# A change to a kernel

A Trainium2 kernel in raw Bass. Each change is traced through the code before it is run; then its result is given, and at the end why.

## The inputs

From the reference program:

~~~python
D_MODEL = 1024
BATCH = 1
SEQ = 1024
DEPTH = 1
N_HEADS = 8
N_KV_HEADS = 2
HEAD_DIM = 64
ATTN_WIDTH = N_HEADS * HEAD_DIM
CONV_CH = D_MODEL - ATTN_WIDTH
N_IDX_HEADS = 8
IDX_DIM = 64
TOPK_MAX = 256
CONV_K = 31
D_FF = 4 * D_MODEL
ROPE_THETA = 500000.0
Q_BLOCK = 128
EPS = 1e-6
SPLITS = (ATTN_WIDTH, N_KV_HEADS * HEAD_DIM, N_KV_HEADS * HEAD_DIM,
          N_IDX_HEADS * IDX_DIM, IDX_DIM, N_IDX_HEADS, 2 * CONV_CH)
D_IN = ATTN_WIDTH + 4 * N_KV_HEADS * HEAD_DIM // 2 + N_IDX_HEADS * IDX_DIM + IDX_DIM + N_IDX_HEADS + 2 * CONV_CH
CHUNK = 64
MIX_WIDTH = D_MODEL
POOL_WIDTH = D_MODEL // 2
POOL_GROUPS = 4
POOL_GROUP_DIM = POOL_WIDTH // POOL_GROUPS
POOL_WINDOWS = (2, 4, 8, 16)
GDN_WIDTH = MIX_WIDTH - POOL_WIDTH
GDN_HEADS = 4
GDN_HEAD_DIM = GDN_WIDTH // GDN_HEADS
CONV_WIDTH = 4
D_FF_2 = 4 * D_MODEL
IN_WIDTH = POOL_WIDTH + 4 * GDN_WIDTH + 2 * GDN_HEADS
_drawn_inputs = setup_inputs
def setup_inputs(seed=0):
    out = dict(first_inputs(seed))
    for name, value in second_inputs(seed + 1).items():
        if name != "x":
            out[name + "_2"] = value
    return out
def setup_inputs(seed=0):
    import zlib
    import numpy as np
    out = dict(_drawn_inputs(seed))
    spreads = {}
    factors = {'b_ada': 3.071,
     'g_mix': 8.0,
     'conv_b': 30.944,
     'conv_norm_g': 23.09,
     'conv_norm_b': 43.07,
     'g_mlp': 5.419,
     'norm_mix_2': 3.5,
     'gdn_norm_2': 22.654,
     'norm_mlp_2': 11.621,
     'norm_final_2': 7.854,
     'pool_scale_2': 3.428}
    for name, (base, spread) in spreads.items():
        noise = np.random.default_rng([zlib.crc32(name.encode()), seed]).standard_normal(out[name].shape)
        drawn = base * np.exp(spread * noise) if base else spread * noise
        out[name] = __import__('jax').numpy.asarray(drawn.astype(out[name].dtype))
    for name, factor in factors.items():
        out[name] = (out[name] * factor).astype(out[name].dtype)
    return out
~~~

## The kernel

This version passes the check below. Parts that the changes do not touch are left out, as marked.

~~~python
import math
from contextlib import ExitStack
import numpy as np
import concourse.bass as bass
from concourse import mybir
ACT = mybir.ActivationFunctionType
ALU = mybir.AluOpType
F32 = mybir.dt.float32
F32R = mybir.dt.float32r
BF16 = mybir.dt.bfloat16
I32 = mybir.dt.int32
I16 = mybir.dt.int16
U16 = mybir.dt.uint16
S = 1024
D = 1024
KT = 8
# ... lines 17 to 47 left out
class Queue:
    def __init__(self, sem):
        self.sem = sem
        self.ops = []
# ... lines 52 to 58 stand in the diff
class Slot:
    def __init__(self, sem):
        self.sem = sem
# ... lines 62 to 66 left out
        self.last = [[] for _ in range(n)]
    def take(self):
        while not self.idle:
            yield lambda: self.idle
        k = min(self.idle, key=lambda k: ended(self.last[k]))
        self.idle.remove(k)
        return k
    def give(self, k, *last):
        self.last[k] = flat(last)
        self.idle.append(k)
def ended(after):
# ... lines 78 to 84 stand in the diff
            live.remove(t)
    def start(t):
# ... lines 87 to 105 stand in the diff
    out = []
    for a in after:
        if a is None:
            continue
        if isinstance(a, list) or (isinstance(a, tuple) and isinstance(a[0], (list, tuple))):
            out += flat(a)
        else:
            out.append(a)
    return out
def program(nc, A, out, dump=None):
    ctx = ExitStack()
    with ctx:
        sem = lambda name: ctx.enter_context(nc.semaphore(name))
        PE, AC, DV, PO, SP = (Queue(sem(n)) for n in ("s_pe", "s_act", "s_dve", "s_pool", "s_sp"))
        base = (nc.sbuf_base + 31) // 32 * 32
        KB = 1024
        def at(name, kb, shape, dt=F32):
            return nc.alloc_sbuf_tensor_at(name, shape, dt, offset=base + int(kb * KB))
        ps = ctx.enter_context(nc.psum_tensor("ps", [128, 4096], F32))
        def size(a):
            return math.prod(a.shape[1:])
        def small_type(a):
# ... lines 128 to 134 stand in the diff
                return q.put(lambda e: e.tensor_scalar(o, i, s1, None, op0), flat(after), us)
            return q.put(lambda e: e.tensor_scalar(o, i, s1, s2, op0, op1), flat(after), us)
        def tt(q, o, a, b, op, *after):
            us = 0.06 + size(o) * (0.165 if op == ALU.pow else 0.00225 if q is PO else 0.00105)
            return q.put(lambda e: e.tensor_tensor(o, a, b, op), flat(after), us)
        def stt(q, o, a, s, b, op0, op1, *after):
            return q.put(lambda e: e.scalar_tensor_tensor(out=o, in0=a, scalar=s, in1=b, op0=op0, op1=op1), flat(after),
                         0.06 + 0.00105 * size(o))
        def ttr(q, o, a, b, init, op0, op1, acc, *after):
            return q.put(lambda e: e.tensor_tensor_reduce(o, a, b, 1.0, init, op0, op1, acc), flat(after), 0.1 + 0.00105 * size(o))
        def cp(q, o, i, *after):
            return q.put(lambda e: e.tensor_copy(o, i), flat(after), 0.06 + 0.00105 * size(o))
        def act(o, i, f, *after, **kw):
            us = 0.2 + 0.00075 * size(o) + (0.2 if "accum_out" in kw else 0.0)
            return AC.put(lambda e: e.activation(o, i, f, **kw), flat(after), us)
        def mm(o, w, x, start, stop, *after):
            us = max(size(x), 64) * (0.00042 if x.dtype == F32R else 0.00168)
            return PE.put(lambda e: e.matmul(o, w, x, start=start, stop=stop), flat(after), us)
        def tr(o, i, idn, *after):
# ... lines 154 to 160 stand in the diff
        bus = [0.0]
        def memset(q, o, v, *after):
            return q.put(lambda e: e.memset(o, v), flat(after), 0.06 + 0.0003 * size(o))
        def bank(b, n=1):
            return ps[:, 512 * b:512 * (b + n)]
        vec = at("vec", 0, [128, NVEC])
        cst = at("cst", 1.25, [128, CST2_AT])
        ones = at("ones", 3, [128, 128])
        small = at("small", 3.5, [128, 256])
        WRAW, WHL, HH, Z = 5, 13, 45, 109
        raw = [at(f"raw{i}", WRAW + 4 * i, [128, 8, 128]) for i in range(2)]
        whl = [at(f"whl{i}", WHL + 8 * i, [128, 2, 8, 128], F32R) for i in range(4)]
        Hhi = at("Hhi", HH, [128, 8, 1024], F32R)
        Hlo = at("Hlo", HH + 32, [128, 8, 1024], F32R)
        def v(name, j=0, n=1):
            a = VEC[name][0] + j
            return vec[:, a:a + n]
        def c(name):
            a, n = CST[name]
            return cst[:, a:a + n]
        small_at = [0]
        def sm(n):
            a = small_at[0]
            small_at[0] += n
            assert small_at[0] <= 256
            return small[:, a:a + n]
        ident = c("ident")
        mod = sm(48)
        d_vec, d_cst, d_c, d_pos = (Slot(sem(n)) for n in ("d_vec", "d_cst", "d_c", "d_pos"))
        d_x = [Slot(sem(f"d_x{i}")) for i in range(8)]
        d_ada = [Slot(sem(f"d_ada{i}")) for i in range(4)]
        d_raw = [Slot(sem(f"d_raw{i}")) for i in range(2)]
        d_out = Slot(sem("d_out"))
        pairs = Buffers(4)
        class Weights:
            def __init__(self):
                self.n = len(STREAM)
                self.loaded = []
                self.split = []
# ... lines 200 to 205 stand in the diff
                if N_P2 <= i < N_O2:
# ... lines 207 to 213 stand in the diff
                for i in range(len(self.split), min(n, self.n)):
# ... lines 215 to 223 left out
            def get(self, i):
                s = whl[self.slot(i)]
                return s[:, 0], s[:, 1], self.split[i]
            def free(self, i, tok):
                self.freed[i] = tok
        W = Weights()
# ... lines 230 to 248 left out
        def gemm(*args):
            return finish(gemm_steps(*args))
# ... lines 251 to 267 left out
        X = at("X", Z, [128, 8, 1024])
        xn = [at(f"xn{i}", Z + 33 + 4 * i, [128, 1024]) for i in range(2)]
        bc0 = at("bc0", Z + 41, [128, 1024])
# ... lines 271 to 287 stand in the diff
        def columns(o, src, first, last, *after, blocks=range(8)):
            tok = None
            for n, b in enumerate(blocks):
                tok = mm(o[:, 128 * n:128 * (n + 1)], src[:, 128 * b:128 * (b + 1)], ones[:, :],
                         first and n % 4 == 0, last and n % 4 == 3, *(after if n == 0 else []))
            return tok
# ... lines 294 to 305 stand in the diff
        ada_in = {}
        t_mod = {}
        def load_ada(j):
            s = ada_n[0] % 4
            ada_n[0] += 1
            ada_in[j] = (ada[s], s, dma(ada[s][:, :], A["ada"][j], d_ada[s], ada_free[s]))
        def modulation(j, silu_c, *after):
            buf, s, t = ada_in[j]
# ... lines 314 to 366 stand in the diff
        a1 = ts(DV, ang[:, :], ang[:, :], LIM, -LIM, ALU.min, ALU.max, a1)
# ... lines 368 to 371 left out
        qi = at("qi", Z, [128, 4, 768])
        KHi, KLi = (at(n, Z + 16 + 4 * i, [128, 1024], F32R) for i, n in enumerate(("KHi", "KLi")))
        acc = [at(f"acc{i}", Z + 24 + 4 * i, [128, 1024]) for i in range(2)]
        q = at("q", Z, [128, 4, 1024])
        KH = [at(f"KH{g}", Z + 16 + 8 * g, [128, 1024], F32R) for g in range(2)]
# ... lines 377 to 384 stand in the diff
        lok = at("lok", Z + 60.75, [128, NKEY], U16)
# ... lines 386 to 392 stand in the diff
# ... lines 393 to 395 left out
        rots, accs = Buffers(3), Buffers(2)
# ... lines 397 to 413 stand in the diff
# ... lines 414 to 421 left out
# ... lines 422 to 430 stand in the diff
        def index_keys(p, t):
# ... lines 432 to 452 left out
        pads = [memset(PO, glu[j][:, 0:32], 0.0, xfree) for j in range(4)]
# ... lines 454 to 458 left out
        def gate(j, p, t):
# ... lines 460 to 464 left out
# ... lines 465 to 518 stand in the diff
            old = [done["scores"], [t_key[i] for i in t_key]]
            r, rd = yield from rope(kf, bank(2 * p, 2), 0, t, old)
# ... lines 521 to 542 left out
        def query(n, p, t):
            yield lambda: len(t_k) == 2 and t_v
            r, rd = yield from rope(q[:, n, :], bank(2 * p, 2), 0, t, t_k, t_v)
# ... lines 546 to 552 stand in the diff
                p = yield from pairs.take()
# ... lines 554 to 560 stand in the diff
# ... lines 561 to 585 left out
        def scores():
# ... lines 587 to 592 left out
            for i in (7, 6, 5, 4, 3, 2):
# ... lines 594 to 607 left out
                for h in range(8):
# ... lines 609 to 615 left out
                    wait.append((h, act(o[:, 0:n], o[:, 0:n], ACT.Relu, m, scale=0.125), p))
# ... lines 617 to 621 left out
                    if h == 3 and i > 2:
# ... lines 623 to 629 stand in the diff
        Tt, cnt, dlt, need, thr, PA, PB, lack = (sm(6) for _ in range(8))
# ... lines 631 to 636 stand in the diff
            part = lambda a: a[:, c0:c1]
# ... lines 638 to 640 left out
            if signs:
                p = yield from pairs.take()
# ... lines 643 to 665 stand in the diff
                t_junk[0] = act(bank(2 * p, 2)[:, 0:n], span(src, i), ACT.Sign, tok, keys[i], t_junk[0], bias=col(Tt, i), accum_out=col(cnt, i))
                return t_junk[0]
# ... lines 668 to 679 stand in the diff
                return tok
            def start(first, *after):
                return memset(DV, part(Tt), 0.5 - first if signs else first, *after)
# ... lines 683 to 706 left out
            for i in tiles:
# ... lines 708 to 710 left out
                e, s = (rot[r][:, 512 * k:512 * (k + 1)].bitcast(U16)[:, 0:n] for k in range(2))
# ... lines 712 to 719 stand in the diff
                a = stt(DV, g, span(lok, i), col(PB, i), g, ALU.is_le, ALU.mult, a)
# ... lines 721 to 725 left out
        def attention():
# ... lines 727 to 861 left out
            pairs.give(Op, o_free)
# ... lines 863 to 875 stand in the diff
                a = tt(DV, lsum[:, :], lsum[:, :], yv[j][:, :], ALU.add, a)
# ... lines 877 to 890 left out
# ... lines 891 to 898 stand in the diff
            pairs.give(p, t)
            for j in range(4):
                yield AC, [t[j]]
# ... lines 902 to 909 stand in the diff
            lo = tt(PO if j % 2 else DV, Hlo[:, 4 + j, :], yv[j][:, :], Hhi[:, 4 + j, :].bitcast(F32), ALU.subtract, t_cv["hi", j], t_att)
            t_mix.append([t_cv["hi", j], lo])
        conv_all = [y_tok[j] for j in range(4)]
        W.held[2] = [pt for pt in (t_att, jnk_free)]
        W.held[3] = [conv_all, t_mix, t_att]
        W.upto(N_O1 + 2)
        XT = at("XT", Z, [128, 8, 1024])
# ... lines 917 to 924 left out
        def modulations():
            loaded = 0
            for n, j in enumerate(mods):
                while loaded < min(32, n + (3 if n < 21 else 2)):
                    s = place(loaded)
                    ada_in[mods[loaded]] = ada[s], s, dma(ada[s][:, :], A["ada"][mods[loaded]], d_ada[s], ada_free[s])
                    loaded += 1
                yield DV, [ada_in[j][2], t_cs2]
                modulation(j, cs2, t_cs2)
        sqs = [at(f"sqs{i}", Z + 48.5 + 4 * i, [128, 1024]) for i in range(2)]
        ssum = at("ssum", Z + 56.5, [128, 1024])
        def square_sums(acc_, sq, *after):
            last = {0: [], 1: []}
            def add(i, hf, tok):
# ... lines 939 to 941 left out
                if n:
# ... lines 943 to 956 stand in the diff
            for hf in range(2):
                sl = slice(512 * hf, 512 * hf + 512)
                for i in range(8):
# ... lines 960 to 963 left out
                    for k in range(8):
                        yield PE, [t_in[k], free[p]]
                        for m, (w, x) in enumerate(((hi, Hhi), (hi, Hlo), (lo, Hhi))):
                            t = mm(bank(2 * p), w[:, k], x[:, k, sl], k == 0 and m == 0, k == 7 and m == 2, t_in[k], split, free[p])
# ... lines 968 to 974 stand in the diff
            a = stt(DV, XT[:, i, sl], bank(2 * p), mod[:, 16 + i:17 + i], XT[:, i, sl], ALU.mult, ALU.add, t, t_xt[i], t_mod[16 + i])
# ... lines 976 to 982 stand in the diff
        xm_free = [t_att] * 4
        def norm1(hf):
# ... lines 985 to 991 stand in the diff
# ... lines 992 to 1010 left out
        def mlp(n0, t_in, start, t_res, scale, drain, cap, by_half):
# ... lines 1012 to 1057 left out
            def down(g):
# ... lines 1059 to 1062 left out
                for sl in HALVES if g == 15 and by_half else (slice(0, 1024),):
                    for d in range(8):
# ... lines 1065 to 1077 left out
                        a = drain(d, sl, o, t, t_res[d], g == 15)
# ... lines 1079 to 1089 left out
            for hf in range(2):
# ... lines 1091 to 1097 stand in the diff
                        yield lambda: scale is None or len(scale) == 2
                        p = yield from pairs.take()
# ... lines 1100 to 1106 stand in the diff
        def main1():
            yield from output(N_O1, t_in1, lambda i: 16 + i in t_mod, drain1, t_half)
            yield lambda: len(t_x1) == 16
            t_res.extend([t_x1[d, 0], t_x1[d, 1]] for d in range(8))
            yield from mlp(N_M1, t_h2, lambda: [t_h2[hf][k] for hf in range(2) for k in range(8)] + list(t_x1.values()) + [t_sq1[0], t_sq1[1]],
                           t_res, None, drain_mlp1, N_P2 + 2, False)
# ... lines 1113 to 1123 left out
        d_sp = [Slot(sem(f"d_sp{i}")) for i in range(8)]
        t_in2, t_spill, sq_tok, t_gg = [], [], [], []
        def next_rows(d, a):
# ... lines 1127 to 1137 left out
                               ts(DV, s2[:, :], sqa[0][:, :], gf2[:, 0:1], 0.0, ALU.mult, ALU.add, q_, t_gg)])
# ... lines 1139 to 1145 stand in the diff
            return both, [both[h // 2][:, h % 2] for h in range(4)]
# ... lines 1147 to 1153 stand in the diff
        gpad = at("gpad", 4.5, [128, 128])
        W2 = WHL + 16
# ... lines 1156 to 1158 left out
        scr = [at(f"scr{i}", Z + kb if kb > 50 else W2 + kb, [128, 4, 128])
               for i, kb in enumerate((9.9375, 11.9375, 13.9375, 84, 90, 92))]
# ... lines 1161 to 1165 left out
        d_cst2, d_wpool = Slot(sem("d_cst2")), Slot(sem("d_wpool"))
# ... lines 1167 to 1173 left out
        tok = {}
# ... lines 1175 to 1287 left out
        SILUZ = [at(f"siluz{j}", Z + 4 * j, [128, 1024]) for j in range(4)]
# ... lines 1289 to 1319 left out
        r1, r2, r3 = sm(8), sm(8), sm(8)
        def norms2():
# ... lines 1322 to 1329 left out
            bank_done(s_2, a)
# ... lines 1331 to 1337 stand in the diff
        def stream():
# ... lines 1339 to 1384 left out
        def delta(p):
            heads = (2 * p, 2 * p + 1)
            pend = []
            def rest_of(it, h, g, gc, t_d, t_qk):
                DT = scr[0] if it % 2 == 0 else scr[2]
# ... lines 1390 to 1402 left out
            for h in heads:
                for g in range(2):
                    DT = scr[0] if it % 2 == 0 else scr[2]
# ... lines 1406 to 1599 left out
        for h in range(4):
# ... lines 1601 to 1609 stand in the diff
# ... lines 1610 to 1614 left out
        W.held[2] = W.held[3] = [pair_end[1], tok["scr"], tok["gemm"], [tok["pout", g] for g in range(4)], tok["xread"]]
        sqt = [at(f"sqt{i}", Z + 85 + 4 * i, [128, 1024]) for i in range(2)]
        ssum2 = at("ssum2", Z + 93, [128, 1024])
        t_x3all = [t_x3[i] for i in range(8)]
        add2, t_sq2 = square_sums(ssum2, sqt, tok["scr"], t_rbc, t_x3all)
# ... lines 1620 to 1626 stand in the diff
# ... lines 1627 to 1629 left out
        def split4(hf):
            sl = HALVES[hf]
            for i in range(8):
                yield lambda: hf in t_half2 and (i, hf) in t_x4
                yield AC, [t_x4[i, hf], t_half2[hf]]
                hi = act(Hhi[:, i, sl], XT[:, i, sl], ACT.Copy, t_x4[i, hf], t_half2[hf], scale=v("norm_mlp_2", i))
                yield DV, [hi]
                lo = stt(DV, Hlo[:, i, sl], XT[:, i, sl], v("norm_mlp_2", i), Hhi[:, i, sl].bitcast(F32), ALU.mult, ALU.subtract, hi)
                t_h4[hf][i] = [hi, lo]
        def norm4():
            t = t_bc4
# ... lines 1641 to 1647 stand in the diff
            scale2.extend([bc4[:, :], t])
# ... lines 1649 to 1655 left out
        ssum3 = at("ssum3", Z + 93, [128, 1024])
        add3, t_sq3 = square_sums(ssum3, sqt, t_bc4)
        def main2():
            yield from output(N_O2, [t_mix2[k] for k in range(8)], lambda i: True, drain2, t_half2)
            yield lambda: len(t_x4) == 16
            t_res2.extend([t_x4[d, 0], t_x4[d, 1]] for d in range(8))
            yield from mlp(N_M2, t_h4, lambda: [t_h4[hf][k] for hf in range(2) for k in range(8)] + [t_sq2[0], t_sq2[1], t_bc4],
                           t_res2, scale2, drain_mlp2, N_M2 + 64, True)
        def last_norm(hf):
# ... lines 1665 to 1678 stand in the diff
                tail.append((dst, ap))
# ... lines 1680 to 1684 left out
        for q in queues:
            for _, after in q.ops:
                for who, n in after:
                    if isinstance(who, Queue):
                        needed.setdefault(who.sem.name, set()).add(n)
        rank = {k: {n: r + 1 for r, n in enumerate(sorted(s))} for k, s in needed.items()}
        def emit(q, e):
            seen = {}
            mine = rank.get(q.sem.name, {})
            for n, (fn, after) in enumerate(q.ops):
                for who, m in after:
                    val = rank[who.sem.name][m] if isinstance(who, Queue) else m
                    if seen.get(who.sem.name, 0) < val:
# ... lines 1698 to 1721 left out
    def put(name, a):
        at, n = CST[name]
        k[:, at:at + n] = a
# ... lines 1725 to 1742 left out
def layout(inp):
# ... lines 1744 to 1762 left out
    w1 = g["w_in"][0]
    qc, kc, vc, qic = w1[:, 0:512], w1[:, 512:640], w1[:, 640:768], w1[:, 768:1280]
# ... lines 1765 to 1771 stand in the diff
# ... lines 1772 to 1794 left out
def kernel(**inputs):
# ... lines 1796 to 1799 left out
    A = {n: nc.dram_tensor(n, a.shape, mybir.dt.from_np(a.dtype), kind="ExternalInput").ap() for n, a in arrays.items()}
    A["spill"] = nc.dram_tensor("spill", (8, 128, 1024), F32).ap()
# ... lines 1802 to 1806 left out
~~~

## The check

Each version is built for the chip and then run in the instruction-level simulator with its race detector on. The run must end, and the outputs must be finite and agree with the reference within bounds. A version can fail by a data race, a semaphore race, a deadlock, NaN or inf, wrong values, a read of memory that it has not written, or a refusal by the build. The simulator fills memory that was never written with NaN and refuses most reads of bytes that still belong to an earlier tile.

## Change 1, to the kernel above

~~~diff
--- before.py
+++ after.py
@@ -52,7 +52,7 @@
         self.at = 0.0
         self.ends = []
     def put(self, fn, after, us=0.1):
-        self.at = max(self.at, ended(after) + 0.06) + us
+        self.at = max(self.at, ended(after) + 0.13) + us
         self.ops.append((fn, after))
         self.ends.append(self.at)
         return (self, len(self.ops) - 1)
@@ -78,7 +78,8 @@
     return max([who.ends[n] for who, n in flat(after)], default=0.0)
 def together(threads, fresh):
     live = []
-    def step(t):
+    def step(n):
+        t = live[n]
         try:
             t[2] = next(t[0])
         except StopIteration:
@@ -87,19 +88,20 @@
         if callable(t[2]):
             return -1.0 if t[2]() else math.inf
         q, after = t[2]
-        return max(q.at, ended(after)) + t[1]
+        return max(q.at, ended(after))
     threads = list(threads)
     while threads or live:
-        for g, bias in threads:
-            live.append([g, bias, None])
-            step(live[-1])
+        for g, rank in threads:
+            live.append([g, rank, None])
+            step(len(live) - 1)
         threads = fresh[:]
         fresh.clear()
         if threads or not live:
             continue
-        t = min(live, key=start)
-        assert start(t) < math.inf
-        step(t)
+        starts = [start(t) for t in live]
+        first = min(starts)
+        assert first < math.inf
+        step(min((t[1], s, n) for n, (t, s) in enumerate(zip(live, starts)) if s <= first + 0.2)[2])
         threads += fresh
         fresh.clear()
 def flat(after):
@@ -128,7 +130,7 @@
             return a.dtype in (BF16, I16, U16)
         def ts(q, o, i, s1, s2, op0, op1, *after, acc=None):
             n = size(o)
-            us = 0.06 + n * (0.0011 if q is PO else 0.00055)
+            us = 0.06 + n * (0.0011 if q is PO or i.name == "ps" else 0.00055)
             if acc is not None:
                 return q.put(lambda e: e.tensor_scalar(o, i, s1, s2, op0, op1, accum_out=acc), flat(after), us + 0.13)
             if op1 is None:
@@ -154,7 +156,7 @@
             return PE.put(lambda e: e.transpose(o, i, idn), flat(after), 0.11)
         def dma(o, i, slot, *after):
             slot.n += 16
-            t = SP.put(lambda e: e.dma_start(o, i).then_inc(slot.sem, 16), flat(after), 0.05)
+            t = SP.put(lambda e: e.dma_start(o, i).then_inc(slot.sem, 16), flat(after), 0.45)
             bus[0] = max(bus[0], SP.ends[t[1]]) + 128 * size(o) * 4 / 3.5e5
             slot.ends[slot.n] = bus[0] + 2.0
             return (slot, slot.n)
@@ -200,6 +202,7 @@
                 self.freed = {}
                 self.held = [None] * 4
                 self.user = [None] * 4
+                self.limit = 4
             def slot(self, i):
                 if i < N_O1:
                     return i if i < 4 else (i - 4) % 2
@@ -207,7 +210,7 @@
                     return (i - N_P2) % 2
                 return (i - N_O1) % 4 if i < N_P2 else (i - N_O2) % 4
             def load(self, n):
-                for i in range(len(self.loaded), min(n, self.n)):
+                for i in range(len(self.loaded), min(n, self.limit)):
                     self.loaded.append(dma(raw[i % 2][:, :, :], A["w"][STREAM[i]], d_raw[i % 2],
                                            self.split[i - 2] if i >= 2 else None))
             def upto(self, n):
@@ -271,17 +274,16 @@
         cs = at("cs", Z + 45, [128, 1024])
         ada = [at(f"ada{i}", Z + 49 + 4 * i, [128, 1024]) for i in range(4)]
         sq = [at(f"sq{i}", Z + 65 + 4 * i, [128, 1024]) for i in range(2)]
-        dg = at("dg", Z + 33, [128, 8, 128])
+        xsq = at("xsq", Z + 89, [128, 1024])
         cosT = at("cosT", Z + 81, [128, 1024])
         sinT = at("sinT", Z + 85, [128, 1024])
         rt = [at(f"rt{i}", Z + 89 + 4 * i, [128, 1024]) for i in range(2)]
         posi = at("posi", Z + 77, [128, 1024], I32)
         ang = at("ang", Z + 73, [128, 1024])
         t_x = [dma(X[:, i, :], A["x"][i], d_x[i]) for i in range(8)]
+        t_c = dma(cs[:, :], A["c"].to_broadcast([128, 1024]), d_c)
         t_vec = dma(vec[:, :], A["vec"], d_vec)
         t_cst = dma(cst[:, :], A["cst"][:, 0:CST2_AT], d_cst)
-        a = dma(cs[:, :], A["c"].to_broadcast([128, 1024]), d_c)
-        t_cs = act(cs[:, :], cs[:, :], ACT.Silu, a)
         t_ones = memset(DV, ones[:, :], 1.0)
         mhalf = sm(8)
         t_mhalf = memset(PO, mhalf, -0.5)
@@ -294,12 +296,11 @@
         def rstd_columns(o, ss, n, *after):
             a = ts(DV, o, ss, 1.0 / n, EPS, ALU.mult, ALU.add, *after)
             return tt(PO, o, o, mhalf[:, 0:o.shape[1]], ALU.pow, a, t_mhalf)
-        def broadcast(o, diag, col, *after):
+        def broadcast(o, col, *after):
             n = col.shape[1]
-            a = tt(DV, diag[:, 0:n, :], ident.unsqueeze(1).to_broadcast([128, n, 128]),
-                   col.unsqueeze(2).to_broadcast([128, n, 128]), ALU.mult, *after)
-            for b in range(0, n, 4):
-                t = mm(o[:, 128 * b:128 * b + 512], ones[:, :], diag[:, b:b + 4, :], True, True, a)
+            for b in range(n):
+                t = mm(o[:, 128 * b:128 * b + 128], col[:, b:b + 1].to_broadcast([128, 128]), ident, b % 4 == 0, b % 4 == 3 or b == n - 1,
+                       *([t_cst, *after] if b == 0 else []))
             return t
         ada_n = [0]
         ada_free = [None] * 4
@@ -314,53 +315,64 @@
             b = ttr(DV, buf[:, :], buf[:, :], silu_c[:, :], v("b_ada", j), ALU.mult, ALU.add, mod[:, j:j + 1], t, t_vec, *after)
             ada_free[s] = b
             t_mod[j] = b
-        t_col = []
-        for i in range(8):
-            a = act(sq[i % 2][:, :], X[:, i, :], ACT.Square, t_x[i], t_col[i - 2] if i >= 2 else None)
-            t_col.append(columns(bank(0, 2), sq[i % 2], i == 0, i == 7, a, t_ones))
         load_ada(8)
         load_ada(0)
         W.load(2)
         load_ada(9)
         load_ada(1)
         t_pos = dma(posi[:, :], A["pos"].to_broadcast([128, 1024]), d_pos)
+        t_s = [None]
+        for i in range(8):
+            a = act(sq[i % 2][:, :] if i else xsq[:, :], X[:, i, :], ACT.Square, t_x[i], t_s[i - 1] if i >= 3 else None)
+            t_s.append(tt(DV, xsq[:, :], xsq[:, :], sq[i % 2][:, :], ALU.add, a, t_s[-1]) if i else a)
+        t_cs = act(cs[:, :], cs[:, :], ACT.Silu, t_c)
+        a = columns(bank(0, 2), xsq, True, True, t_s[-1], t_ones)
+        modulation(8, cs, t_cs)
+        r8 = sm(8)
+        a = rstd_columns(r8, bank(0, 2)[:, 0:1024:128], D, a)
+        modulation(0, cs, t_cs)
+        a = broadcast(bank(2, 2), r8, a)
+        t_dg = a
+        load_ada(10)
+        load_ada(2)
         W.upto(2)
-        modulation(8, cs, t_cs)
-        modulation(0, cs, t_cs)
-        r8 = sm(8)
-        a = rstd_columns(r8, bank(0, 2)[:, 0:1024:128], D, t_col[-1])
-        a = broadcast(bank(2, 2), dg, r8, a, t_cst)
-        t_bc0 = act(bc0[:, :], bank(2, 2), ACT.Copy, a)
         free = pairs.last
         free[0] = [a]
-        free[1] = [t_bc0]
         Amul = sm(8)
         t_h = []
-        xn_free = [None, None]
+        xn_free = [t_dg, None]
         for i in range(8):
             if i:
                 modulation(8 + i, cs, t_cs)
                 modulation(i, cs, t_cs)
-            if 1 <= i < 7:
-                load_ada(9 + i)
-                load_ada(1 + i)
+            if 1 <= i < 6:
+                load_ada(10 + i)
+                load_ada(2 + i)
             g = stt(DV, Amul[:, i:i + 1], mod[:, 8 + i:9 + i], 1.0, v("g_mix", i), ALU.add, ALU.mult, t_mod[8 + i])
             s = xn[i % 2]
-            a = stt(DV, s[:, :], X[:, i, :], Amul[:, i:i + 1], bc0[:, :], ALU.mult, ALU.mult, t_x[i], t_bc0, g, xn_free[i % 2])
+            a = stt(DV, s[:, :], X[:, i, :], Amul[:, i:i + 1], bc0[:, :] if i else bank(2, 2), ALU.mult, ALU.mult,
+                    t_x[i], t_bc0 if i else t_dg, g, xn_free[i % 2])
             hi = act(Hhi[:, i, :], s[:, :], ACT.Identity, a, t_mod[i], bias=mod[:, i:i + 1])
-            lo = stt(DV, Hlo[:, i, :], s[:, :], mod[:, i:i + 1], Hhi[:, i, :].bitcast(F32), ALU.add, ALU.subtract, hi)
+            if i == 0:
+                t_bc0 = act(bc0[:, :], bank(2, 2), ACT.Copy, t_dg)
+                free[1] = [t_bc0, a]
+            if i < 2:
+                lo = stt(DV, Hlo[:, i, :], s[:, :], mod[:, i:i + 1], Hhi[:, i, :].bitcast(F32), ALU.add, ALU.subtract, hi)
+            else:
+                a = ts(PO, s[:, :], s[:, :], 1.0, mod[:, i:i + 1], ALU.mult, ALU.add, hi)
+                lo = tt(PO, Hlo[:, i, :], s[:, :], Hhi[:, i, :].bitcast(F32), ALU.subtract, a)
             xn_free[i % 2] = lo
             t_h.append([hi, lo])
             if i == 0:
                 W.upto(4)
+        W.limit = W.n
         C1 = 6.25
         C2 = math.floor((2 * math.pi - C1) * 2 ** 16) / 2 ** 16
         C3 = 2 * math.pi - C1 - C2
         MAGIC = 12582912.0
         LIM = 3.1415925
-        a0 = cp(DV, ang[:, :], posi[:, :], t_pos)
-        a0 = ts(DV, ang[:, :], ang[:, :], c("freq"), None, ALU.mult, None, a0, t_cst)
-        a1 = ts(DV, rt[0][:, :], ang[:, :], 1.0 / (2 * math.pi), MAGIC, ALU.mult, ALU.add, a0)
+        a0 = act(ang[:, :], posi[:, :], ACT.Copy, t_pos, t_cst, scale=c("freq"))
+        a1 = ts(DV, rt[0][:, :], ang[:, :], 1.0 / (2 * math.pi), MAGIC, ALU.mult, ALU.add, a0, t_dg)
         a1 = ts(DV, rt[0][:, :], rt[0][:, :], MAGIC, None, ALU.subtract, None, a1)
         for k in (C1, C2, C3):
             a1 = stt(DV, ang[:, :], rt[0][:, :], -k, ang[:, :], ALU.mult, ALU.add, a1)
@@ -377,8 +389,7 @@
         KL = [at(f"KL{g}", Z + 20 + 8 * g, [128, 1024], F32R) for g in range(2)]
         glu = [at(f"glu{j}", Z + 32 + j * 4.125, [128, 1056]) for j in range(4)]
         W2 = WHL + 16
-        yv = [at("y0", Z + 48.5, [128, 1024])] + [at(f"y{j}", Z + 32 + (j - 1) * 4.125, [128, 1024]) for j in range(1, 4)]
-        yd = at("yd", W2 + 8, [128, 1024])
+        yv = [at("y0", Z + 48.5, [128, 1024])] + [at(f"y{j}", Z + 32 + (j - 1) * 4.125, [128, 1024]) for j in (1, 2)] + [at("y3", W2 + 8, [128, 1024])]
         NKEY = 128 * 33
         hik = at("hik", Z + 52.5, [128, NKEY], I16)
         mb = at("mb", Z + 52.5, [128, NKEY], BF16)
@@ -386,7 +397,7 @@
         V = at("V", Z + 69, [128, 8, 128])
         QS = [at(f"QS{i}", Z + 73 + 4 * i, [128, 8, 128], F32R) for i in range(2)]
         rot = [at("rot0", Z + 89, [128, 1024]), at("rot1", Z + 93, [128, 1024]), at("rot2", W2 + 12, [128, 1024])]
-        jnk = [at("jnk0", Z + 97, [128, 896], U16), at("jnk1", W2, [128, 896], U16)]
+        jnk = [at("jnk0", Z + 97, [128, 896], U16), at("jnk1", W2, [128, 1024], U16)]
         PT = [at(f"PT{i}", W2 + 2 + 2 * i, [128, 4, 128]) for i in range(3)]
         early_P = [at(f"eP{i}", HH + 48 + i, [128, 256]) for i in range(3)]
         early_S = [at(f"eS{i}", HH + 52 + i, [128, 256]) for i in range(2)]
@@ -397,17 +408,26 @@
         rots.last[0] = rots.last[1] = [t_cos, t_sin]
         fresh = []
         w4 = [W.get(n) for n in range(4)]
-        t_qi = [None] * 4
-        for kt in range(KT):
-            for n in range(4):
-                t_qi[n] = gemm(bank(2 * n, 2), w4[n], (Hhi, Hlo), [(kt, kt)], kt == 0, kt == KT - 1,
-                               t_h[kt], free[n] if kt == 0 else None)
+        t_first = [None] * 4
+        def first_product(n, kt, m):
+            part, x = ((0, Hhi), (1, Hhi), (0, Hlo))[m]
+            for half in range(2):
+                t_first[n] = mm(bank(2 * n + half), w4[n][part][:, kt], x[:, kt, 512 * half:512 * half + 512], kt == 0 and m == 0,
+                             kt == KT - 1 and m == 2, w4[n][2][part], t_h[kt][m // 2], free[n] if kt == 0 else None)
+        for kt in range(KT - 2):
+            for m in range(3):
+                for n in range(4):
+                    first_product(n, kt, m)
         for n in range(4):
-            W.free(n, t_qi[n])
+            for kt in (KT - 2, KT - 1):
+                for m in range(3):
+                    first_product(n, kt, m)
+        for n in range(4):
+            W.free(n, t_first[n])
         pairs.idle.clear()
         xfree = t_h
         hold = []
-        hold.append(t_qi)
+        hold.append(t_first)
         def rope(o, src, t0, src_tok, *after, rows=128):
             n = 1024 - t0
             k = yield from rots.take()
@@ -422,9 +442,9 @@
             rots.give(k, r)
             return r, b
         t_qr, t_ki, t_ws, glu_tok, t_k, t_v, t_q, done = {}, [], [], {}, [], [], [], {}
-        def query_turn(n):
-            t_qr[n], rd = yield from rope(qi[:, n, :], bank(2 * n, 2)[:, 256:1024], 256, t_qi[n], xfree)
-            pairs.give(n, rd)
+        def query_turn(n, p, t):
+            t_qr[n], rd = yield from rope(qi[:, n, :], bank(2 * p, 2)[:, 256:1024], 256, t, xfree)
+            pairs.give(p, rd)
         wif, kr = acc
         small_1 = small_at[0]
         ws = sm(48).rearrange("p (i h) -> p i h", h=8)
@@ -465,54 +485,32 @@
             glu_tok[j] = tt(DV, glu[j][:, 32:], glu[j][:, 32:], rot[k][:, :], ALU.mult, a_tok[j], b)
             rots.give(k, glu_tok[j])
         y_tok = {}
-        left = {}
         def conv_pool():
-            tok = None
-            for j in range(4):
-                yield lambda: j in glu_tok and (j == 0 or j - 1 in y_tok)
-                left[j] = [0, 31]
+            for j in range(3):
+                yield lambda: j in glu_tok
                 y, after = yv[j], [glu_tok[j], pads, y_tok.get(j - 1)]
                 yield PO, after
                 a = ts(PO, y[:, :], glu[j][:, 2:1026], v("conv_w", 31 * j), v("conv_b", j), ALU.mult, ALU.add, *after, xfree)
-                left[j][0] = 1
-                while left[j][0] < left[j][1]:
-                    k = left[j][0]
-                    left[j][0] += 1
+                for k in range(1, 31):
                     r = yield from rots.take()
                     src, w = glu[j][:, 2 + k:1026 + k], v("conv_w", 31 * j + k)
-                    if AC.at + 0.5 < PO.at:
-                        m = act(rot[r][:, :], src, ACT.Copy, after, rots.last[r], hold, scale=w)
-                    else:
-                        yield PO, rots.last[r]
-                        m = ts(PO, rot[r][:, :], src, w, 0.0, ALU.mult, ALU.add, after, rots.last[r], hold)
+                    yield AC, [after, rots.last[r]]
+                    m = act(rot[r][:, :], src, ACT.Copy, after, rots.last[r], hold, scale=w)
                     yield PO, [m]
                     a = tt(PO, y[:, :], y[:, :], rot[r][:, :], ALU.add, a, m)
                     rots.give(r, a)
-                done[j, "pool"] = a
-                yield lambda: (j, "dve") in done
-                if done[j, "dve"]:
-                    yield DV, [a]
-                    a = tt(DV, y[:, :], y[:, :], yd[:, :], ALU.add, a, done[j, "dve"])
                 y_tok[j] = a
         def conv_dve():
-            last = [hold]
-            for j in range(4):
-                yield lambda: j in left and left[j][0] > 0
-                a = None
-                while left[j][0] < left[j][1]:
-                    yield DV, [glu_tok[j]]
-                    if left[j][0] >= left[j][1]:
-                        break
-                    left[j][1] -= 1
-                    k = left[j][1]
-                    src, w = glu[j][:, 2 + k:1026 + k], v("conv_w", 31 * j + k)
-                    if a is None:
-                        a = ts(DV, yd[:, :], src, w, None, ALU.mult, None, glu_tok[j], pads, last, y_tok.get(j - 1))
-                    else:
-                        a = stt(DV, yd[:, :], src, w, yd[:, :], ALU.mult, ALU.add, a)
-                done[j, "dve"] = a
-                yield lambda: j in y_tok
-                last = [y_tok[j]]
+            yield lambda: 3 in glu_tok
+            a, y = None, yv[3]
+            for k in range(31):
+                yield DV, [glu_tok[3]]
+                src, w = glu[3][:, 2 + k:1026 + k], v("conv_w", 93 + k)
+                if k == 0:
+                    a = ts(DV, y[:, :], src, w, v("conv_b", 3), ALU.mult, ALU.add, glu_tok[3], pads, hold)
+                else:
+                    a = stt(DV, y[:, :], src, w, y[:, :], ALU.mult, ALU.add, a)
+            y_tok[3] = a
         def key(p, t):
             yield lambda: "scores" in done and len(t_key) == 6
             kf = q[:, 3, :]
@@ -546,7 +544,7 @@
             pairs.give(p, rd)
             t_q.append(r)
         def projections():
-            todo = ([index_keys], [gate_input, 0], [gate, 0], [gate_input, 1], [gate, 1], [key], [value],
+            todo = ([query_turn, 3], [gate_input, 0], [gate, 0], [gate_input, 1], [gate, 1], [key], [value],
                     *([query, n] for n in range(4)), [gate_input, 2], [gate, 2], [gate_input, 3], [gate, 3])
             for n, (then, *arg) in enumerate(todo):
                 n += 4
@@ -554,7 +552,7 @@
                 W.upto(min(n + 2, N_O1))
                 t = yield from paced(gemm_steps(bank(2 * p, 2), W.get(n), (Hhi, Hlo), [(k, k) for k in range(8)], True, True, free[p]))
                 W.free(n, t)
-                fresh.append((then(*arg, p, t), 0.0))
+                fresh.append((then(*arg, p, t), 1))
             done["proj"] = t
         koff = {}
         for i in (3, 4, 5, 6, 2, 7):
@@ -623,7 +621,7 @@
                         t_qs[i - 1] = split_low((i - 1) % 2, qi, sl, t_qs[i - 1])
                 qs_free[k] = [m]
                 yield from add(*wait.pop(0))
-                fresh.append((sortable(i, s, sums_of[0]), 0.0))
+                fresh.append((sortable(i, s, sums_of[0]), 1))
             done["scores"] = [qs_free[0], qs_free[1]]
         SIGNS, COUNTS = (2, 7), (3, 4, 5, 6)
         colno = {3: 0, 4: 1, 5: 2, 6: 3, 2: 4, 7: 5}
@@ -631,6 +629,10 @@
         t_mb = {}
         jnk_free = [None, None]
         jnk_n = [0]
+        def running_count(o, i, *after):
+            n = size(o)
+            return DV.put(lambda e: e.tensor_tensor_scan(o, i, c("zero").to_broadcast([128, n]), 0.0, ALU.add, ALU.max),
+                          flat([t_cst, *after]), 0.06 + 0.00105 * n)
         def select(tiles, signs):
             col = lambda a, i: a[:, colno[i]:colno[i] + 1]
             c0, c1 = colno[tiles[0]], colno[tiles[0]] + len(tiles)
@@ -643,23 +645,16 @@
                 t_junk = [free[p]]
             def count(i, src, tok):
                 n = 128 * (i + 1)
-                k = jnk_n[0] % 2
-                jnk_n[0] += 1
+                k = jnk_n[0] % 2 if i < 7 else 1
+                jnk_n[0] = k + 1
                 jnk_free[k] = ts(DV, jnk[k][:, 0:n], span(src, i), col(Tt, i), col(need, i), ALU.is_ge, ALU.add,
                                  tok, keys[i], jnk_free[k], hold, xfree, acc=col(cnt, i))
                 return jnk_free[k]
             def count_all(src, tok):
                 n = []
                 for i in tiles:
-                    if i < 7:
-                        yield DV, []
-                        n.append(count(i, src, tok))
-                    else:
-                        r = yield from rots.take()
-                        yield DV, rots.last[r]
-                        n.append(ts(DV, rot[r][:, 0:512].bitcast(U16), span(src, i), col(Tt, i), col(need, i), ALU.is_ge, ALU.add,
-                                    tok, keys[i], rots.last[r], hold, acc=col(cnt, i)))
-                        rots.give(r, n[-1])
+                    yield DV, []
+                    n.append(count(i, src, tok))
                 return n
             def sign(i, src, tok):
                 n = 128 * (i + 1)
@@ -668,12 +663,15 @@
             def search(src, tok):
                 step = 32768.0
                 for _ in range(16):
-                    yield (AC if signs else DV), [tok]
-                    n = [(sign if signs else count)(i, src, tok) for i in tiles]
+                    n = []
+                    for i in tiles:
+                        yield (AC if signs else DV), [tok]
+                        n.append((sign if signs else count)(i, src, tok))
                     if signs:
                         yield DV, n
                         b = [ts(DV, col(dlt, i), col(cnt, i), col(thr, i), 0.5, ALU.is_ge, ALU.subtract, t, tok) for i, t in zip(tiles, n)]
                     else:
+                        yield DV, n
                         b = ts(DV, part(dlt), part(cnt), 0.0, 0.5, ALU.is_ge, ALU.subtract, n, tok)
                     tok = stt(DV, part(Tt), part(dlt), -step if signs else step, part(Tt), ALU.mult, ALU.add, b)
                     step /= 2
@@ -712,8 +710,7 @@
                 g = rot[r][:, 512:1024].bitcast(BF16)[:, 0:n]
                 a = ts(DV, e, span(hik, i), col(PA, i), None, ALU.is_equal, None, tA, keys[i], rots.last[r], hold)
                 a = stt(DV, e, span(lok, i), col(PB, i), e, ALU.is_equal, ALU.mult, a, tB)
-                b = DV.put(lambda q_: q_.tensor_tensor_scan(s, e, c("zero").to_broadcast([128, n]), 0.0, ALU.add, ALU.max),
-                           flat([a, t_cst]), 0.06 + 0.00105 * n)
+                b = running_count(s, e, a)
                 b = stt(DV, e, s, col(lack, i), e, ALU.is_le, ALU.mult, b, t_l)
                 yield DV, []
                 a = ts(DV, g, span(hik, i), col(PA, i), NEG, ALU.is_le, ALU.mult, b)
@@ -863,13 +860,12 @@
             pairs.give(Tp, pt_bank)
         lsq = [at(f"lsq{j}", HH + 16 + 4 * j, [128, 1024]) for j in range(2)]
         lsum = at("lsum", HH + 24, [128, 1024])
-        ldg = at("ldg", HH + 28, [128, 8, 128])
         r8b = sm(8)
         t_cv = {}
         def conv_norm():
             yield lambda: "proj" in done and len(y_tok) == 4
             t_h_read = done["proj"]
-            yield DV, [y_tok[3]]
+            yield DV, [y_tok[2], y_tok[3]]
             a = tt(DV, lsum[:, :], yv[0][:, :], yv[1][:, :], ALU.add, [y_tok[j] for j in range(4)], t_h_read)
             for j in (2, 3):
                 yield DV, []
@@ -891,8 +887,8 @@
             yield PE, [s]
             a = columns(o, lsum, True, True, s, t[3])
             a = rstd_columns(r8b, o[:, 0:1024:128], 512, a)
-            yield DV, [a]
-            a = broadcast(o, ldg, r8b, a, t_h_read)
+            yield PE, [a]
+            a = broadcast(o, r8b, a)
             for j in range(4):
                 yield DV, [a]
                 t[j] = tt(DV, yv[j][:, :], yv[j][:, :], o, ALU.mult, a)
@@ -902,8 +898,8 @@
                 t[j] = act(yv[j][:, :], yv[j][:, :], ACT.Silu, t[j], scale=v("conv_norm_g", j), bias=v("conv_norm_b", j))
                 hi = act(Hhi[:, 4 + j, :], yv[j][:, :], ACT.Copy, t[j], t_cv[3], a)
                 t_cv["hi", j] = hi
-        together([(query_turn(n), -0.3) for n in range(4)] + [(projections(), 0.2), (scores(), -0.3), (select(SIGNS, True), -0.5),
-                 (select(COUNTS, False), -0.4), (attention(), 0.0), (conv_pool(), 0.0), (conv_dve(), 1.5), (conv_norm(), 0.0)], fresh)
+        together([(index_keys(0, t_first[0]), 1)] + [(query_turn(n, n + 1, t_first[n + 1]), 1) for n in range(3)] + [(projections(), 2), (scores(), 1), (select(SIGNS, True), 0),
+                 (select(COUNTS, False), 3), (attention(), 2), (conv_pool(), 4), (conv_dve(), 5), (conv_norm(), 2)], fresh)
         t_att = done["att"]
         t_proj = done["proj"]
         for j in range(4):
@@ -943,14 +939,14 @@
                     a = tt(DV if DV.at < PO.at + 0.6 else PO, acc_[:, sl], acc_[:, sl], sq[n % 2][:, sl], ALU.add, a, last[hf][n - 1])
                 last[hf].append(a)
             return add, last
-        def row_norm(r, diag, p, acc_, hf, after):
+        def row_norm(r, p, acc_, hf, after):
             o = bank(2 * p)
             yield PE, [after]
             a = columns(o, acc_, True, True, after, free[p], blocks=range(4 * hf, 4 * hf + 4))
             yield DV, [a]
             a = rstd_columns(r, o[:, 0:512:128], D, a)
-            yield DV, [a]
-            return broadcast(bank(2 * p + 1), diag, r, a, t_att)
+            yield PE, [a]
+            return broadcast(bank(2 * p + 1), r, a)
         add1, t_sq1 = square_sums(ssum, sqs, t_att, conv_all, t_mix)
         t_x1, t_half, t_h2 = {}, {}, [{}, {}]
         def output(n0, t_in, ready, drain, halves):
@@ -968,7 +964,7 @@
                     W.free(n, t)
                     W.upto(n + 3)
                     yield lambda: ready(i)
-                    fresh.append((drain(i, hf, sl, p, t), -0.2))
+                    fresh.append((drain(i, hf, sl, p, t), 0))
                 halves[hf] = t
         def drain1(i, hf, sl, p, t):
             yield DV, [t]
@@ -976,7 +972,6 @@
             pairs.give(p, a)
             t_x1[i, hf] = a
             add1(i, hf, a)
-        dg2 = [at(f"dg2{i}", Z + 69 + 2 * i, [128, 4, 128]) for i in range(2)]
         r8c = sm(8)
         xm = [at(f"xm{i}", Z + 73 + 2 * i, [128, 512]) for i in range(4)]
         Amul2 = sm(8)
@@ -985,7 +980,7 @@
             yield lambda: len(t_sq1[hf]) == 8 and hf in t_half
             sl = slice(512 * hf, 512 * hf + 512)
             p = yield from pairs.take()
-            bc = yield from row_norm(r8c[:, 4 * hf:4 * hf + 4], dg2[hf], p, ssum, hf, t_sq1[hf][-1])
+            bc = yield from row_norm(r8c[:, 4 * hf:4 * hf + 4], p, ssum, hf, t_sq1[hf][-1])
             for i in range(8):
                 yield lambda: 32 + i in t_mod and 24 + i in t_mod
                 yield DV, [bc]
@@ -1091,7 +1086,7 @@
                 for f in range(3):
                     t = yield from up(f, first[f], hf)
                     if hf == 1:
-                        fresh.append((hidden(f, first[f], t), -0.3))
+                        fresh.append((hidden(f, first[f], t), 0))
             for g in range(17):
                 for f in (2 * g, 2 * g + 1):
                     if 3 <= f < 32:
@@ -1100,7 +1095,7 @@
                         W.upto(min(chunk["up", f // 2] + f % 2 + 2, cap))
                         for hf in range(2):
                             t = yield from up(f, p, hf)
-                        fresh.append((hidden(f, p, t), -0.3))
+                        fresh.append((hidden(f, p, t), 0))
                         yield PE, []
                 if g > 0:
                     yield from down(g - 1)
@@ -1139,7 +1134,7 @@
             else:
                 sq_tok.append([tt(PO, s1[:, :], s1[:, :], sqa[d % 2][:, :], ALU.add, q_, sq_tok[-1]),
                                stt(DV, s2[:, :], sqa[d % 2][:, :], gf2[:, d:d + 1], s2[:, :], ALU.mult, ALU.add, q_, sq_tok[-1])])
-        together([(main1(), 0.0), (norm1(0), -0.2), (norm1(1), -0.2), (modulations(), 0.3)], fresh)
+        together([(main1(), 1), (norm1(0), 0), (norm1(1), 0), (modulations(), 2)], fresh)
         t_x2, t_mlp = t_res, done["mlp"]
         def heads4(name, kb):
             both = [at(f"{name}{p}", Z + 40 * p + kb, [128, 2, 8, 128]) for p in range(2)]
@@ -1147,7 +1142,6 @@
         (_, KN), (_, KTp), (_, QT), (_, VN), (QD2, QD) = (
             heads4(n, 8 * i) for i, n in enumerate(("KN", "KTp", "QT", "VN", "QD")))
         rrbc = at("rrbc", Z + 80, [128, 1024])
-        dg3 = at("dg3", Z + 84, [128, 8, 128])
         Nd, Rb, Qb, rowb = (at(n, Z + 84 + 2 * i, [128, 16, 32]) for i, n in enumerate(("Nd", "Rb", "Qb", "rowb")))
         vtmp = at("vtmp", Z + 94, [128, 1024])
         un = [at(f"un{i}", Z + 98 + 0.125 * i, [128, 32]) for i in range(6)]
@@ -1331,7 +1325,7 @@
             a = ts(DV, r2, r2, 1.0 / D, EPS, ALU.mult, ALU.add, a)
             a = tt(PO, r2, r2, mhalf, ALU.pow, a)
             a = tt(DV, r3, r1, r2, ALU.mult, a)
-            a = broadcast(o, dg3, r3, a, sq_tok)
+            a = broadcast(o, r3, a)
             a = act(rrbc[:, :], o, ACT.Copy, a, t_old)
             bank_done(s, a)
             tok["rr"] = a
@@ -1601,9 +1595,8 @@
             gate_out(h)
         d_xt = [Slot(sem(f"d_xt{i}")) for i in range(8)]
         rbc = at("rbc", Z + 84, [128, 1024])
-        dg4 = at("dg4", Z + 88, [128, 8, 128])
         o, old, s = job_banks()
-        a = broadcast(o, dg4, r1, tok["r1"], old, tok["scr"])
+        a = broadcast(o, r1, tok["r1"], old)
         t_rbc = act(rbc[:, :], o, ACT.Copy, a, tok["scr"])
         bank_done(s, t_rbc)
         t_x3 = {}
@@ -1620,7 +1613,6 @@
         t_x4, t_half2, t_h4, scale2, t_x5 = {}, {}, [{}, {}], [], {}
         r4, r5 = sm(8), sm(8)
         bc4 = at("bc4", Z + 81, [128, 1024])
-        dg5 = [at(f"dg5{i}", Z + 85 + 2 * i, [128, 4, 128]) for i in range(2)]
         def drain2(i, hf, sl, p, t):
             yield DV, [t, t_x3[i]]
             a = tt(DV, XT[:, i, sl], bank(2 * p), XT[:, i, sl], ALU.add, t, t_x3[i])
@@ -1641,7 +1633,7 @@
             for hf in range(2):
                 yield lambda: len(t_sq2[hf]) == 8
                 p = yield from pairs.take()
-                a = yield from row_norm(r4[:, 4 * hf:4 * hf + 4], dg5[hf], p, ssum2, hf, [t_sq2[hf][-1], t_sq2[hf][-2], t_x3all])
+                a = yield from row_norm(r4[:, 4 * hf:4 * hf + 4], p, ssum2, hf, [t_sq2[hf][-1], t_sq2[hf][-2], t_x3all])
                 yield AC, [a]
                 t.append(act(bc4[:, HALVES[hf]], bank(2 * p + 1), ACT.Copy, a, t_x3all, tok["rr"], [tok["z", j] for j in range(4)]))
                 pairs.give(p, t[-1])
@@ -1665,14 +1657,14 @@
             yield lambda: len(t_sq3[hf]) == 8
             sl = HALVES[hf]
             p = yield from pairs.take()
-            a = yield from row_norm(r5[:, 4 * hf:4 * hf + 4], dg5[hf], p, ssum3, hf, [t_sq3[hf][-1], t_sq3[hf][-2]])
+            a = yield from row_norm(r5[:, 4 * hf:4 * hf + 4], p, ssum3, hf, [t_sq3[hf][-1], t_sq3[hf][-2]])
             for i in range(8):
                 yield DV, [a]
                 b = stt(DV, XT[:, i, sl], XT[:, i, sl], v("norm_final_2", i), bank(2 * p + 1), ALU.mult, ALU.mult, a, t_sq3[hf], t_x5[i, hf])
                 if out is not None:
                     dma(out[i][:, sl], XT[:, i, sl], d_out, b)
             pairs.give(p, b)
-        together([(main2(), 0.0), (split4(0), -0.2), (split4(1), -0.2), (norm4(), 0.0), (last_norm(0), 0.0), (last_norm(1), 0.0)], fresh)
+        together([(main2(), 1), (split4(0), 0), (split4(1), 0), (norm4(), 0), (last_norm(0), 1), (last_norm(1), 1)], fresh)
         tail = []
         if dump:
             for name, (ap, dst) in dump(locals()).items():
@@ -1765,7 +1757,7 @@
     kiw = np.concatenate([w1[:, 1280:1352], np.zeros((1024, 56), f)], 1)
     cu = w1[:, 1352:2376]
     cu = np.concatenate([cu[:, 128 * j + o:128 * j + o + 128] for j in range(4) for o in (0, 512)], 1)
-    w1 = np.concatenate([qic, kiw, cu[:, 0:512], kc, vc, qc, cu[:, 512:1024]], 1)
+    w1 = np.concatenate([kiw, qic, cu[:, 0:512], kc, vc, qc, cu[:, 512:1024]], 1)
     def mlp(wu, wd):
         u, d = up(wu), wd.reshape(32, 128, 8, 128)
         out = []
~~~

### Trace

1. Hunks in order.
- Cost constants and `together` (rank instead of bias): emission order only. `ts` now reads `i.name`.
- `Weights.limit = 4`: caps the `raw` loads until `W.limit = W.n`.
- `dg` removed, `xsq` at Z+89; `t_c` and the Silu moved.
- `broadcast`: one matmul per column, stride-0 `lhsT`, `ident` as the moving operand.
- Prologue: squares summed in `xsq`, `ada` loads reordered, first `stt` reads banks 2-3, `lo` on Pool for i >= 2, `ang` made on ACT.
- `y3` at W2+8, `jnk1` 1024 wide.
- `first_product` on banks 0-7; `query_turn(n, p, t)`.
- Convolution split: j 0-2 on ACT and Pool, j 3 on DVE.
- `count` for tile 7, extra yields in `search`, `running_count` factored out.
- `ldg`, `dg2` to `dg5` removed, with their waits.
- `w1` columns now `kiw, qic`.

2. Squares. `t_s` starts as `[None]`, so `t_s[k+1]` is trip k's token. Trip 0 writes `xsq`. Trip 1 writes `sq[1]` and its add waits `t_s[1]`; trip 2 writes `sq[0]`. Can trip 3 overwrite `sq[1]` early? It waits `t_s[2]`, the add of trip 1, which is the reader. Trip 7 waits `t_s[6]`, trip 5's add, again `sq[1]`. Closed.

3. `xsq` shares Z+89 with `rt[0]`. The first write of `rt[0]` now carries `t_dg`. That token follows `columns` through `rstd_columns` (the DVE `ts` waits the last column matmul, the Pool `pow` waits the `ts`). The Trainium skill, "TensorE: Matmul & The Clock Gate", states that matmuls complete in program order, so all eight reads of `xsq` are over.

4. `broadcast`. out[m, n] = sum over k of col[k, b] * ident[k, n] = col[n, b], the value the diagonal form gave. With n = 8, `start` is set at b = 0 and b = 4, one per bank. The Trainium skill, "PSUM — Partial Sum Buffer", says the first flag clears the bank's bits and later matmuls overwrite where the bit is clear; b = 1..3 use disjoint columns, so they overwrite. Both operands are fp32 in SBUF with partitions on dim 0. On a stationary operand with step 0 the Trainium skill does not say; this stays open.

5. `ada` slots. Loads 8, 0, 9, 1 take slots 0-3. Loads 10 and 2 come after `modulation(8)` and `modulation(0)`, so `ada_free[0]` and `ada_free[1]` are set. Trip 1 modulates 9 and 1, then loads 11 and 3 into slots 2 and 3. Trip 5 loads 15 and 7; trip 7 uses them. Each slot has one DMA in flight per semaphore (slot 0: 16, 32, 48, 64).

6. Banks 2-3 have two readers at i = 0: the DVE `stt`, and `t_bc0 = act(bc0, bank(2, 2), ACT.Copy, t_dg)`, which does not name `a`. Do they collide? On the ACT queue `hi = act(..., a, t_mod[i])` stands directly before and waits for `a` to complete. The PSUM page gives ScalarE's queue as strict FIFO, so the copy cannot start before that wait is met. The next writer waits `free[1] = [t_bc0, a]`. The `stt` has a single PSUM input. Banks 0-1 are rewritten after `free[0]`, which is `t_dg`, itself after the DVE read of them.

7. Pool `lo`, i >= 2. The `ts` rewrites `s` in place after `hi`, the ACT reader of `s`, and `hi` also carries `t_mod[i]`. The `tt` waits that `ts`. All operands are in SBUF. `xn_free[i % 2] = lo` guards trip i+2. The value is (s + mod) - Hhi, as before.

8. `ang`. The ACT copy waits `t_pos` and `t_cst`; Z+73..77 has no earlier tenant (`sq[1]` ends at Z+73). Positions of this size convert exactly and one multiply rounds once. Whether an int32 input is accepted on ACT the Trainium skill does not say.

9. `W.limit`. `upto(4)` needs loads 0-3, inside the cap. The body of `upto` is left out, so where load 4 is issued cannot be read. The shape of `split[i]`, indexed by `[part]`, is also left out.

10. `first_product`. m = 0 is hi with Hhi, m = 1 lo with Hhi, m = 2 hi with Hlo; `t_h[kt][m // 2]` picks `hi, hi, lo` accordingly. Each bank 2n + half has one `start` (kt 0, m 0) and one `stop` (kt 7, m 2). Chunk 0 is now `kiw` and goes to `index_keys(0, t_first[0])`; chunks 1-3 go to `query_turn(n, n + 1, ...)`; chunk 4 is the fourth `qic` block and `todo[0]` is `[query_turn, 3]`. The layout agrees.

11. `index_keys` starts earlier, and `acc`, `KHi`, `KLi` (Z+16..32) lie on `X[:, 4..7]`. Is X still read? `t_first[0]` waited `t_h[7][1]`, PE waited every earlier `t_h` before it, and each `hi` follows the `stt` that reads `X[:, i]`. The squares ended before `t_dg`. So X is dead at `t`; the function body itself is left out.

12. Convolution. `y1` lies on `glu0` and `y2` on `glu1`. The first write waits `y_tok.get(j - 1)`, which is set because the loop is sequential, and that last add chains through all 30 ACT reads. `y3` at W2+8 (37..41 KiB) is in `whl[3]` (37..45): the k = 0 `ts` waits `hold`, which holds `t_first`. `PT` ends at W2+8 and `rot2` starts at W2+12. The slot returns to weights under `W.held[3] = [conv_all, t_mix, t_att]`, and `t_mix` includes the last reads of `yv[3]`. Taps 93..123 equal 31*3 + k, with the bias at k = 0.

13. `count`. Tile 7 has n = 1024 and k = 1; `jnk1` is 2048 bytes and ends exactly at `PT0` (W2+2). Tiles up to 6 have n <= 896 and fit `jnk0`. Each write waits `jnk_free[k]`. The interleaved searches touch columns 0-3 and 4-5 separately.

14. Waits removed with the diagonals: `t_h_read`, `t_att`, `sq_tok`, `tok["scr"]` guarded the SBUF diagonal, which no longer exists. The PSUM targets remain guarded: `conv_norm` by `a` after the DVE read of `o`; `row_norm` by `free[p]` on the preceding `columns`; the `r1` call by `old`, with `t_rbc` still waiting `tok["scr"]`. The start of `norms2` is left out.

15. New emission order. Apart from accesses ordered by their place in the queue, such as the copy in step 6 and the later matmuls of `broadcast` and `columns`, the printed accesses carry their own tokens, and tokens always name instructions already queued. `key` and `query` hold a pair while waiting on `scores`; the lines that ration pairs are left out.

16. Weighing. No printed line shows an unordered access, a wrong index or a wrong value. The open points are build-time ones: the stride-0 `lhsT`, the int32 ACT input, `i.name`, and the unseen `upto`; after them comes a dependence in unseen code exposed by reordering. The riskiest new access is the ACT read of banks 2-3 beside the DVE read, closed by `hi = act(Hhi[:, i, :], s[:, :], ACT.Identity, a, ...)` ahead of it. The version is expected to pass.

Verdict before the run: it passes the check (chance of passing: 64 in 100).

### Result

The version passed the check.

## Why change 1 passed

A near version failed with a data race:

~~~text
RaceCondition: Single-core race (core 0)
READ(rot0_103) without proper synchronization with prior op WRITE(rot0_103) which is Activation instruction #218, but this READ is only synchronized with Activation instructions through #215.
Prior Instruction I-13364 : ACT Activation wait:S[s_pool]>=68 out=[dt.float32@rot0_103_set:[[1024, 128], [1, 1024]]] in=[dt.float32@glu0_89_set+24:[[1056, 128], [1, 1024]], 0, dt.float32@vec_49_set+135:[[293, 128], [1, 1]], 0] func=ActivationFunctionType.Copy  update:S[s_act]++1
[cut]
~~~

From that version to this one:

~~~diff
--- before.py
+++ after.py
@@ -630,4 +630,8 @@
         jnk_free = [None, None]
         jnk_n = [0]
+        def running_count(o, i, *after):
+            n = size(o)
+            return DV.put(lambda e: e.tensor_tensor_scan(o, i, c("zero").to_broadcast([128, n]), 0.0, ALU.add, ALU.max),
+                          flat([t_cst, *after]), 0.06 + 0.00105 * n)
         def select(tiles, signs):
             col = lambda a, i: a[:, colno[i]:colno[i] + 1]
@@ -707,6 +711,5 @@
                 a = ts(DV, e, span(hik, i), col(PA, i), None, ALU.is_equal, None, tA, keys[i], rots.last[r], hold)
                 a = stt(DV, e, span(lok, i), col(PB, i), e, ALU.is_equal, ALU.mult, a, tB)
-                b = DV.put(lambda q_: q_.tensor_tensor_scan(s, e, c("zero").to_broadcast([128, n]), 0.0, ALU.add, ALU.max),
-                           flat([a, t_cst]), 0.06 + 0.00105 * n)
+                b = running_count(s, e, a)
                 b = stt(DV, e, s, col(lack, i), e, ALU.is_le, ALU.mult, b, t_l)
                 yield DV, []
~~~

`put` only stores the lambda in `self.ops`; `emit` walks `q.ops` after all generators have finished. A lambda reads its free names when called, so one written inside a loop sees the last trip's values. The rule comes from the code.

The near version had `DV.put(lambda q_: q_.tensor_tensor_scan(s, e, ... [128, n] ...` inside `for i in tiles:`. Every scan of one `select` call therefore used the last tile's `s`, `e` and `n`, hence the last `rot[r]`. Its waits, `flat([a, t_cst])`, were evaluated at once and cover only the current tile's buffer.

The message's writer is `m = act(rot[r][:, :], src, ACT.Copy, ...)` in `conv_pool`: `glu0` at offset 24 = 2 + k gives j = 0, k = 22. The Pool add waits `m`, so it is not the reader. The reader is cut from the message. It is likely an earlier tile's scan reaching `rot0` while the convolution held it, ordered only through #215, not #218.

`b = running_count(s, e, a)` closes this: `o`, `i` and `n` are bound per call, so the scan stays in the buffer guarded by `rots.last[r]`.

The original kernel has the same inline lambda. It was likely protected by `take` returning one `r` for all tiles, where the last tile (7 or 6) is the longest. The `take` line is left out; not run.

The trace in hindsight. The forecast was right, but the line the near version shows to matter went unexamined: step 1 lists "`running_count` factored out" and no step tests it. Step 16 ranks the ACT read of banks 2-3 as riskiest instead.

Step 1 is false in "emission order only": the estimated times also pick the buffer in `take` (`min(self.idle, key=...ended...)`) and the engine in `DV if DV.at < PO.at + 0.6 else PO`.

The counts in steps 2, 5, 12 and 13 recount correctly. Steps 9, 11, 14 and 15 rested on left-out lines. The pass settles that build and simulator accept the stride-0 `lhsT`, the int32 ACT input and `i.name`; the chip is not run.

To carry over. Where instructions are queued as lambdas and emitted later, check every lambda written directly in a loop for names the loop rebinds. Recheck them when a change to costs or scheduling can alter which rotating buffer each trip receives.
